# A change to a kernel

A Trainium2 kernel in Tile for eight cores. Each change is traced through the code before it is run; then its result is given, and at the end why.

## The inputs

From the reference program:

~~~python
D_MODEL = 2048
BATCH = 1
SEQ = 256
DEPTH = 1
DEC_BATCH = 1
DEC_SEQ = 256
PAST_LEN = 128
GRID_W = 64
NA_HEADS = 8
NA_HEAD_DIM = 128
NA_WIN_H = 8
NA_WIN_W = 16
MLA_HEADS = 8
Q_LORA = 512
KV_LORA = 512
NOPE_DIM = 128
ROPE_DIM = 64
V_DIM = 128
ROPE_BASE = 10000.0
Q_BLOCK = 128
N_EXPERTS = 16
EC_CAPACITY = 2
EXPERT_FF = 1024
EPS = 1e-6
NA_WIDTH = NA_HEADS * NA_HEAD_DIM
MLA_WIDTH = MLA_HEADS * V_DIM
MIX_WIDTH = NA_WIDTH + MLA_WIDTH
QK_DIM = NOPE_DIM + ROPE_DIM
P_TOTAL = 3 * NA_WIDTH + Q_LORA + KV_LORA + ROPE_DIM
SPLITS = (NA_WIDTH, 2 * NA_WIDTH, 3 * NA_WIDTH, 3 * NA_WIDTH + Q_LORA, 3 * NA_WIDTH + Q_LORA + KV_LORA)
kernel_name = 'hymba_na_mla_expert_choice_encoder'
_drawn_inputs = setup_float32
def setup_float32(seed: int = 0) -> dict:
    key = jax.random.key(0)
    ks = jax.random.split(key, 24)
    f32 = jnp.float32
    L = DEPTH
    def nrm(k, shape, fan_in):
        return jax.random.normal(k, shape, f32) * (fan_in ** -0.5)
    def gain(k, shape):
        return 1.0 + 0.05 * jax.random.normal(k, shape, f32)
    return {
        'x_prompt': jax.random.normal(ks[0], (BATCH, SEQ, D_MODEL), f32),
        'x_sample': jax.random.normal(ks[1], (DEC_BATCH, DEC_SEQ, D_MODEL), f32),
        'norm1_g': gain(ks[2], (L, D_MODEL)),
        'w_in': nrm(ks[3], (L, D_MODEL, P_TOTAL), D_MODEL),
        'na_q_norm': gain(ks[4], (L, NA_HEAD_DIM)),
        'na_k_norm': gain(ks[5], (L, NA_HEAD_DIM)),
        'na_rpb': 0.02 * jax.random.normal(ks[6], (L, NA_HEADS, 2 * NA_WIN_H - 1, 2 * NA_WIN_W - 1), f32),
        'q_a_norm': gain(ks[7], (L, Q_LORA)),
        'w_q_up': nrm(ks[8], (L, Q_LORA, MLA_HEADS * QK_DIM), Q_LORA),
        'kv_a_norm': gain(ks[9], (L, KV_LORA)),
        'w_kv_up': nrm(ks[10], (L, KV_LORA, MLA_HEADS * (NOPE_DIM + V_DIM)), KV_LORA),
        'mla_qn_norm': gain(ks[11], (L, NOPE_DIM)),
        'mla_qr_norm': gain(ks[12], (L, ROPE_DIM)),
        'mla_kn_norm': gain(ks[13], (L, NOPE_DIM)),
        'mla_kr_norm': gain(ks[14], (L, ROPE_DIM)),
        'na_out_norm': gain(ks[15], (L, NA_WIDTH)),
        'mla_out_norm': gain(ks[16], (L, MLA_WIDTH)),
        'w_out': nrm(ks[17], (L, MIX_WIDTH, D_MODEL), MIX_WIDTH),
        'norm2_g': gain(ks[18], (L, D_MODEL)),
        'w_router': nrm(ks[19], (L, D_MODEL, N_EXPERTS), D_MODEL),
        'w_gate': nrm(ks[20], (L, N_EXPERTS, D_MODEL, EXPERT_FF), D_MODEL),
        'w_up': nrm(ks[21], (L, N_EXPERTS, D_MODEL, EXPERT_FF), D_MODEL),
        'w_down': nrm(ks[22], (L, N_EXPERTS, EXPERT_FF, D_MODEL), EXPERT_FF),
    }
def setup_float32(seed=0):
    import zlib
    import numpy as np
    out = dict(_drawn_inputs(seed))
    spreads = {}
    factors = {'na_rpb': 3.702,
     'mla_qr_norm': 3.684,
     'mla_kr_norm': 3.103,
     'mla_qn_norm': 4.958,
     'mla_kn_norm': 4.629,
     'norm2_g': 2.785}
    for name, (base, spread) in spreads.items():
        noise = np.random.default_rng([zlib.crc32(name.encode()), seed]).standard_normal(out[name].shape)
        drawn = base * np.exp(spread * noise) if base else spread * noise
        out[name] = __import__('jax').numpy.asarray(drawn.astype(out[name].dtype))
    for name, factor in factors.items():
        out[name] = (out[name] * factor).astype(out[name].dtype)
    return out
def setup_inputs():
    return {k: jnp.asarray(v).astype(jnp.bfloat16) for k, v in setup_float32(0).items()}
~~~

## The kernel

This version passes the check below.

~~~python
import numpy as np
from concourse import bass, mybir
CORES = ("core_a", "core_b", "hbm")
F32 = mybir.dt.float32
BF = mybir.dt.bfloat16
F16 = mybir.dt.float16
F32R = mybir.dt.float32r
ACT = mybir.ActivationFunctionType
ALU = mybir.AluOpType
AX = mybir.AxisListType
EPS = 1e-6
GROUPS = [list(range(8))]
KB = 1024
N_C = 15
CHUNK_AT = ([134 + 4 * i for i in range(N_C)] + [54 + 4 * i for i in range(7)] + [82 + 4 * i for i in range(9)]
            + [34, 38] + [42, 46, 50] + [0, 4, 8, 12])
def input_shard_spec():
    return {
        "na_rpb": (None, CORES, None, None),
        "q_a_norm": (None, ("core_b", "hbm")),
        "kv_a_norm": (None, ("core_b", "hbm")),
        "w_q_up": (None, None, CORES),
        "w_kv_up": (None, None, CORES),
        "na_out_norm": (None, CORES),
        "mla_out_norm": (None, CORES),
        "w_out": (None, None, CORES),
        "w_gate": (None, CORES, None, None),
        "w_up": (None, CORES, None, None),
        "w_down": (None, CORES, None, None),
    }
def _tables():
    i = np.arange(256)
    inv = (1.0 / (np.float32(10000.0) ** (np.arange(16, dtype=np.float32) / np.float32(16)))).astype(np.float32)
    ar = (i // 64).astype(np.float32)[:, None] * inv
    ac = (i % 64).astype(np.float32)[:, None] * inv
    tab = np.zeros((128, 256), np.float32)
    for d in range(64):
        a = ar if d < 32 else ac
        j = d % 16
        tab[d] = np.cos(a[:, j])
        tab[64 + d] = np.sin(a[:, j]) * (-1.0 if d % 32 < 16 else 1.0)
    eye = np.eye(128, dtype=np.float32)
    dup = (np.arange(128)[:, None] % 64 == np.arange(128)[None, :] % 64).astype(np.float32)
    rsum = (np.arange(128)[:, None] % 16 == np.arange(16)[None, :]).astype(np.float32)
    slot = (np.arange(128) % 32 + 1).astype(np.float32)[:, None]
    return tab, eye, dup, rsum, slot
def kernel(tc, ins, outs):
    nc = tc.nc
    pid = nc.partition_id()
    tab, eye, dup, rsum, slot = _tables()
    iota = np.tile(np.arange(1, 33, dtype=np.float32)[None], (128, 1))
    half8 = np.zeros((128, 2), np.float32)
    half8[:4, 0] = 1 / 512.0
    half8[4:8, 1] = 1 / 512.0
    d_eye = nc.inline_tensor(eye, name="c_eye")
    cst = np.concatenate([tab, dup, rsum, slot, iota, half8], axis=1)
    d_cst = nc.inline_tensor(np.ascontiguousarray(cst), name="c_cst")
    own = np.zeros((8, 128, 72), np.float32)
    for c in range(8):
        own[c, :, 0] = float(c >= 4)
        own[c, :, 1:65] = tab[:, (c % 4) * 64:(c % 4) * 64 + 64]
        for sx in range(2):
            for e in range(2):
                own[c, sx * 32 + 2 * c + e, 65 + sx * 2 + e] = 1.0
    d_own = nc.inline_tensor(own.reshape(8 * 128, 72), name="c_own")
    from contextlib import ExitStack
    with ExitStack() as ctx:
        sb = ctx.enter_context(tc.tile_pool(name="sb", bufs=1))
        ar = ctx.enter_context(tc.tile_pool(name="ar", bufs=1))
        wk = ctx.enter_context(tc.tile_pool(name="wk", bufs=3))
        def at(off, shape, dt, name, bufs=1):
            return ar.tile(shape, dt, name=name, tag=name, offset=int(off * KB), bufs=bufs)
        psp = ctx.enter_context(tc.tile_pool(name="ps", bufs=8, space=bass.MemoryType.PSUM))
        dr = ctx.enter_context(tc.tile_pool(name="dr", bufs=1, space=bass.MemoryType.DRAM))
        def ps(shape=(128, 512), dt=F32, name="ps"):
            return psp.tile(list(shape), dt, name=name, tag="ps")
        V, S, G, T = nc.vector, nc.scalar, nc.gpsimd, nc.tensor
        mm = T.matmul
        def rsq(out, in_, scale=1.0, bias=0.0):
            S.activation(out=out, in_=in_, func=ACT.Ln, scale=scale, bias=bias)
            S.activation(out=out, in_=out, func=ACT.Exp, scale=-0.5)
        S.preload_act_table_set("natural_log_exp_and_others")
        DEP = mybir.DependencyInfo(mybir.DependencyClass.Sync, mybir.DependencyReason.DATA)
        ORD = mybir.DependencyInfo(mybir.DependencyClass.NoSync, mybir.DependencyReason.DATA)
        pin = tc.keep_in_program_order
        win = ins["w_in"][0].rearrange("(k p) n -> p k n", p=128)
        wl = at(54, [128, 16, 128], BF, "wl")
        wpe = at(74, [128, 16, 64], BF, "wpe")
        wqkv = at(34, [128, 3, 16, 128], BF, "wqkv")
        x = at(178, [128, 4, 2048], BF, "x")
        eyef = sb.tile([128, 128], F32, name="eyef")
        gre = sb.tile([18, 128], BF, name="gre")
        grr = sb.tile([2, 128], BF, name="grr")
        grn = sb.tile([22, 128], BF, name="grn")
        S.dma_start(out=gre[0:16], in_=ins["norm1_g"][0].rearrange("(k p) -> k p", p=128))
        G.dma_start(out=eyef[:], in_=d_eye[:, :])
        nc.sync.dma_start(out=wl[:], in_=win[:, :, bass.ds(pid * 128 + 3072, 128)])
        S.dma_start(out=gre[16:17], in_=ins["q_a_norm"][0:1, :])
        S.dma_start(out=gre[17:18], in_=ins["kv_a_norm"][0:1, :])
        S.dma_start(out=grr[0:1, 0:64], in_=ins["mla_qr_norm"][0:1, :])
        S.dma_start(out=grr[1:2, 0:64], in_=ins["mla_kr_norm"][0:1, :])
        for s, k in enumerate(("x_prompt", "x_sample")):
            xv = ins[k][0].rearrange("(t p) d -> p t d", p=128)
            for t in range(2):
                nc.sync.dma_start(out=x[:, 2 * s + t], in_=xv[:, t])
        eyeb = sb.tile([128, 128], BF, name="eyeb")
        V.tensor_copy(out=eyeb[:], in_=eyef[:])
        eyeh = sb.tile([128, 128], F16, name="eyeh")
        V.tensor_copy(out=eyeh[:], in_=eyef[:])
        owt = sb.tile([128, 72], F32, name="owt")
        G.dma_start(out=owt[:], in_=d_own[bass.ds(pid * 128, 128), :])
        cstt = sb.tile([128, 435], F32, name="cstt")
        G.dma_start(out=cstt[:], in_=d_cst[:, :])
        rpbb = at(91.5, [64, 15, 31], BF, "rpbb")
        G.dma_start(out=rpbb[:], in_=ins["na_rpb"][0].rearrange("o a b -> o (a b)").to_broadcast([64, 465]).rearrange("o (a b) -> o a b", b=31))
        flg, tabo = owt[:, 0:1], owt[:, 1:65]
        esel = owt[0:48, 65:69].rearrange("p (s e) -> p s e", s=2)
        tabt, dupt, rsumt = cstt[:, 0:256], cstt[:, 256:384], cstt[:, 384:400]
        slott, iotat, half8t = cstt[:, 400:401], cstt[:, 401:433], cstt[0:8, 433:435]
        nc.sync.dma_start(out=wpe[:], in_=win[:, :, 4096:4160])
        for i in range(3):
            nc.sync.dma_start(out=wqkv[:, i], in_=win[:, :, bass.ds(pid * 128 + 1024 * i, 128)])
        for r, n in ((16, "na_q_norm"), (17, "na_k_norm"), (18, "mla_qn_norm"), (19, "mla_kn_norm"),
                     (20, "na_out_norm"), (21, "mla_out_norm")):
            G.dma_start(out=grn[r:r + 1], in_=ins[n][0:1, :])
        G.dma_start(out=grn[0:16], in_=ins["norm2_g"][0].rearrange("(k p) -> k p", p=128))
        rp = at(94.5, [64, 7, 128], BF, "rp")
        G.memset(rp[:], 0.0)
        G.tensor_copy(out=rp[:, :, 48:79], in_=rpbb[:, 4:11])
        dscr = dr.tile([64 * 896], BF, name="dscr")
        nc.sync.dma_start(out=dscr[:].rearrange("(a b) -> a b", a=64), in_=rp[:].rearrange("p a b -> p (a b)"))
        wq = at(82, [128, 4, 192], BF, "wq")
        nc.sync.dma_start(out=wq[:], in_=ins["w_q_up"][0].rearrange("(k p) n -> p k n", p=128))
        wkv = at(83.5, [128, 4, 256], BF, "wkv")
        nc.sync.dma_start(out=wkv[:], in_=ins["w_kv_up"][0].rearrange("(k p) n -> p k n", p=128))
        bias = at(90.5, [128, 2, 4, 64], BF, "bias")
        for rq in range(4):
            base = (3 - rq) * 128 + 63
            src = bass.AP(tensor=dscr[:].tensor, offset=dscr[:].offset + base, ap=[[895, 64], [128, 4], [1, 64]])
            nc.sync.dma_start(out=bias[(rq % 2) * 64:(rq % 2) * 64 + 64, rq // 2], in_=src)
        wo = at(46, [128, 16, 256], BF, "wo")
        wr = sb.tile([128, 2, 16], BF, name="wr")
        g2o = sb.tile([128, 2], BF, name="g2o")
        onesb = sb.tile([128, 128], BF, name="onesb")
        V.memset(onesb[:], 1.0)
        onesf = sb.tile([128, 128], F32, name="onesf")
        V.memset(onesf[:], 1.0)
        c8 = sb.tile([8, 128], F32, name="c8")
        V.memset(c8[:], 1.0 / 1024)
        wge = [ins["w_gate"][0, e].rearrange("(k p) f -> p k f", p=128) for e in range(2)]
        wue = [ins["w_up"][0, e].rearrange("(k p) f -> p k f", p=128) for e in range(2)]
        wde = [ins["w_down"][0, e].rearrange("(k p) f -> p k f", p=128) for e in range(2)]
        order = [(src[e][:, kq * 2:kq * 2 + 2]) for src in (wge, wue) for kq in range(8) for e in range(2)]
        order += [wde[e][:, kq:kq + 1] for kq in range(8) for e in range(2)]
        stream = []
        prev = []
        def push(count):
            for _ in range(count):
                n = len(stream)
                if n >= len(order):
                    return
                src = order[n]
                t = ar.tile([128, 2048], BF, name="wch", tag="wch%d" % n, offset=CHUNK_AT[n % len(CHUNK_AT)] * KB)
                i = nc.sync.dma_start(out=t[:].rearrange("p (k f) -> p k f", f=src.shape[2]), in_=src)
                if len(prev) >= 2:
                    tc.add_manual_dep(i.ins, prev[-2].ins.name, DEP, reason="pace")
                if prev:
                    tc.add_manual_dep(i.ins, prev[-1].ins.name, ORD, reason="order")
                prev.append(i)
                stream.append(t)
        gsw = grr[:, 64:128].rearrange("o (a b c) -> o a b c", a=2, b=2)
        gsr = grr[:, 0:64].rearrange("o (a b c) -> o a b c", a=2, b=2)
        g1c = sb.tile([128, 18], F32, name="g1c")
        g1b = g1c[:, 0:16].unsqueeze(2).to_broadcast([128, 16, 128])
        g1b6 = g1c[:, 0:16].unsqueeze(2).to_broadcast([128, 16, 64])
        lhi = wl
        llo = at(58, [128, 16, 128], BF, "llo")
        gl = sb.tile([128, 1], F32, name="gl")
        ssq = sb.tile([128, 4], F32, name="ssq")
        junk = at(70, [128, 2048], BF, "junk")
        xT = at(0, [128, 16, 512], BF, "xT")
        grc = sb.tile([128, 2], F32, name="grc")
        tk = sb.tile([128, 64], F32, name="tk")
        phi = at(62, [128, 16, 128], BF, "phi")
        plo = at(66, [128, 16, 128], BF, "plo")
        payf = at(78, [128, 512], F32, "payf")
        pay = payf[:].bitcast(BF)
        lfs = {}
        def lf_mul(i):
            lfs[i] = at(118, [128, 4, 128], F32, "f5", 2)
            V.tensor_tensor(out=lfs[i][:], in0=wl[:, 4 * i:4 * i + 4], in1=g1b[:, 4 * i:4 * i + 4], op=ALU.mult)
            S.copy(out=lhi[:, 4 * i:4 * i + 4], in_=lfs[i][:])
        def lf_lo(i):
            V.tensor_tensor(out=llo[:, 4 * i:4 * i + 4], in0=lfs[i][:], in1=lhi[:, 4 * i:4 * i + 4], op=ALU.subtract)
        xps = {}
        def x_tr(t):
            for h in range(2):
                p = ps((128, 8, 128), BF)
                for kk in range(8):
                    T.transpose(p[:, kk], x[:, t, (h * 8 + kk) * 128:(h * 8 + kk + 1) * 128], eyeb[:])
                xps[t, h] = p
        def x_ev(t):
            S.copy(out=xT[:, 0:8, t * 128:(t + 1) * 128], in_=xps[t, 0][:])
            V.tensor_copy(out=xT[:, 8:16, t * 128:(t + 1) * 128], in_=xps[t, 1][:])
        def pf_mul(i):
            lfs[i] = at(118, [128, 8, 64], F32, "f5", 2)
            ks = slice(8 * i, 8 * i + 8)
            V.tensor_tensor(out=lfs[i][:], in0=wpe[:, ks], in1=g1b6[:, ks], op=ALU.mult)
            S.copy(out=phi[:, ks, 0:64], in_=lfs[i][:])
        def pf_lo(i):
            ks = slice(8 * i, 8 * i + 8)
            V.tensor_tensor(out=plo[:, ks, 0:64], in0=lfs[i][:], in1=phi[:, ks, 0:64], op=ALU.subtract)
        lat_ps = [ps((128, 256)) for _ in range(2)]
        def lat(s, hl):
            w = (lhi, llo)[hl]
            for k in range(16):
                mm(lat_ps[s][:], lhsT=w[:, k], rhs=xT[:, k, s * 256:(s + 1) * 256],
                   start=hl == 0 and k == 0, stop=hl == 1 and k == 15)
        def payload(s):
            a = slice(s * 256, (s + 1) * 256)
            b = slice(512 + s * 256, 512 + (s + 1) * 256)
            V.tensor_scalar(out=pay[:, a], in0=lat_ps[s][:], scalar1=gl[:], scalar2=None, op0=ALU.mult)
            V.scalar_tensor_tensor(out=pay[:, b], in0=lat_ps[s][:], scalar=gl[:], in1=pay[:, a], op0=ALU.mult, op1=ALU.subtract)
        E3 = {mybir.EngineType.PE, mybir.EngineType.DVE, mybir.EngineType.Activation}
        with tc.manual_schedule(engines=E3):
            p = ps((128, 18), BF)
            T.transpose(p[:], gre[:], eyeb[:18, :18])
            V.tensor_copy(out=g1c[:], in_=p[:])
            lf_mul(0)
            lf_mul(1)
            lf_lo(0)
            x_tr(0)
            x_tr(1)
            x_tr(2)
            lf_mul(2)
            lf_lo(1)
            x_ev(0)
            lf_mul(3)
            x_ev(1)
            lf_lo(2)
            lf_lo(3)
            for t in range(2):
                S.activation(out=junk[:], in_=x[:, t], func=ACT.Square, accum_out=ssq[:, t:t + 1])
            lat(0, 0)
            x_tr(3)
            lat(0, 1)
            x_ev(2)
            x_ev(3)
            lat(1, 0)
            lat(1, 1)
            for b in range(2):
                V.tensor_copy(out=gsw[:, :, b], in_=gsr[:, :, 1 - b])
            pf_mul(0)
            pf_mul(1)
            pf_lo(0)
            pf_lo(1)
            V.tensor_tensor(out=gl[:], in0=g1c[:, 17:18], in1=g1c[:, 16:17], op=ALU.subtract)
            V.scalar_tensor_tensor(out=gl[:], in0=gl[:], scalar=flg, in1=g1c[:, 16:17], op0=ALU.mult, op1=ALU.add)
            payload(0)
            for i in range(2):
                for t in (phi, plo):
                    tv = t[:, 8 * i:8 * i + 8].rearrange("p k (h a b c) -> p k h a b c", h=2, a=2, b=2)
                    for b in range(2):
                        for a in range(2):
                            G.tensor_copy(out=tv[:, :, 1, a, b], in_=tv[:, :, 0, a, 1 - b])
            xTo = at(76, [128, 16, 64], BF, "xTo")
            V.tensor_copy(out=xTo[:], in_=xT[:, :, bass.ds(pid * 64, 64)])
            gw = wqkv[:].bitcast(F16)
            def gw_act(i, ks):
                for k in ks:
                    S.activation(out=gw[:, i, k], in_=wqkv[:, i, k], func=ACT.Copy, scale=g1c[:, k:k + 1])
            gw_act(0, range(16))
            payload(1)
            lsq = at(122, [128, 512], BF, "b5", 2)
            for s in range(2):
                S.activation(out=lsq[:, s * 256:(s + 1) * 256], in_=lat_ps[s][:], func=ACT.Square)
            p = ps((128, 2), BF)
            T.transpose(p[:], grr[:], eyeb[:2, :2])
            V.tensor_copy(out=grc[:], in_=p[:])
            V.tensor_scalar(out=tk[:], in0=tabo, scalar1=grc[:, 1:2], scalar2=None, op0=ALU.mult)
            kp = ps((128, 64))
            n = 0
            for w in (phi, plo):
                for k in range(16):
                    mm(kp[:], lhsT=w[:, k], rhs=xTo[:, k], start=n == 0, stop=n == 31)
                    n += 1
            p = ps((1, 512))
            mm(p[:], lhsT=onesb[:, 0:1], rhs=lsq[:], start=True, stop=True)
            pay2 = at(112.5, [1, 512], F32, "pay2")
            S.copy(out=pay2[:], in_=p[:])
            S.activation(out=junk[:], in_=x[:, 3], func=ACT.Square, accum_out=ssq[:, 3:4])
            kpt = sb.tile([128, 64], F32, name="kpt")
            V.tensor_tensor(out=kpt[:], in0=kp[:], in1=tk[:], op=ALU.mult)
            kps = sb.tile([64, 64], F32, name="kps")
            S.activation(out=kps[:], in_=kp[0:64], func=ACT.Square, scale=0.125)
            for t in range(2, 4):
                S.activation(out=junk[:], in_=x[:, t], func=ACT.Square, accum_out=ssq[:, t:t + 1])
            for i in (1, 2):
                V.tensor_tensor(out=gw[:, i], in0=wqkv[:, i], in1=g1b, op=ALU.mult)
            raws, qk, sqs = [], [], []
            def na_proj(i):
                raw = ps()
                for k in range(16):
                    mm(raw[:], lhsT=gw[:, i, k], rhs=xT[:, k], start=k == 0, stop=k == 15)
                raws.append(raw)
            na_proj(0)
            na_proj(1)
            ms1 = sb.tile([128, 4], F32, name="ms1")
            V.tensor_scalar(out=ms1[:], in0=ssq[:], scalar1=1.0 / 2048, scalar2=EPS, op0=ALU.mult, op1=ALU.add)
            p = ps((1, 512))
            for t in range(4):
                mm(p[:, t * 128:(t + 1) * 128], lhsT=ms1[:, t:t + 1], rhs=eyef[:], start=True, stop=True)
            eps1 = at(114.5, [1, 512], BF, "eps1")
            V.tensor_scalar(out=eps1[:], in0=p[:], scalar1=EPS, scalar2=None, op0=ALU.mult)
            eps1o = sb.tile([1, 64], BF, name="eps1o")
            V.tensor_copy(out=eps1o[:], in_=eps1[:, bass.ds(pid * 64, 64)])
            kd = ps((128, 64))
            mm(kd[:], lhsT=dupt, rhs=kpt[:], start=True, stop=True)
            pvT = ps()
            for k in range(16):
                mm(pvT[:], lhsT=gw[:, 2, k], rhs=xT[:, k], start=k == 0, stop=k == 15)
            km = ps((128, 64))
            mm(km[:], lhsT=onesf[0:64, :], rhs=kps[:], start=True, stop=False)
            mm(km[:], lhsT=onesb[0:1, :], rhs=eps1o[:], start=False, stop=True)
            kr = sb.tile([128, 64], F32, name="kr")
            rsq(kr[:], km[:])
            r1 = sb.tile([128, 4], F32, name="r1")
            rsq(r1[:], ms1[:])
            vT = at(118, [128, 512], F32, "f5", 2)
            V.tensor_copy(out=vT[:], in_=pvT[:])
            kpay = at(80, [128, 64], F32, "kpay")
            V.tensor_tensor(out=kpay[:], in0=kd[:], in1=kr[:], op=ALU.mult)
        lallf = at(16, [128, 8, 512], F32, "lall")
        lall = lallf[:].bitcast(BF)
        kall = at(32, [128, 8, 64], F32, "kall")
        lss = at(110.5, [8, 512], F32, "lss")
        with tc.collective(replica_groups=GROUPS, shared_outs=[lallf[:], lss[:], kall[:]], sems=3) as cc:
            i0 = cc.remote_dma_broadcast_einops(lallf[:], payf[:], remote_sem=cc.sems[0], repeat="R p f -> S p R f")
            i1 = cc.remote_dma_broadcast_einops(lss[:], pay2[:], remote_sem=cc.sems[1], repeat="R p f -> S (R p) f")
            i2 = cc.remote_dma_broadcast_einops(kall[:], kpay[:], remote_sem=cc.sems[2], repeat="R p f -> S p R f")
            cc.wait_inc(cc.sems[0], i0, acquire=[lallf[:]])
            cc.wait_inc(cc.sems[1], i1, acquire=[lss[:]])
            cc.wait_inc(cc.sems[2], i2, acquire=[kall[:]])
        xres = sb.tile([128, 2, 512], BF, name="xres")
        pin(G.tensor_copy(out=xres[:], in_=xT[:, bass.ds(pid * 2, 2), :]))
        gc = sb.tile([128, 22], F32, name="gc")
        p = ps((128, 22), BF)
        pin(T.transpose(p[:], grn[:], eyeb[:22, :22]))
        pin(V.tensor_copy(out=gc[:], in_=p[:]))
        tq = sb.tile([128, 256], F32, name="tq")
        pin(G.tensor_scalar(out=tq[:], in0=tabt, scalar1=grc[:, 0:1], scalar2=None, op0=ALU.mult))
        half8b = sb.tile([8, 2], BF, name="half8b")
        pin(V.tensor_copy(out=half8b[:], in_=half8t))
        eselb = sb.tile([48, 2, 2], BF, name="eselb")
        pin(V.tensor_copy(out=eselb[:], in_=esel))
        onesr = sb.tile([128, 128], F32R, name="onesr")
        pin(V.tensor_copy(out=onesr[:], in_=onesf[:]))
        for h in range(2):
            b = bias[h * 64:h * 64 + 64].rearrange("p q r c -> p (q r) c")
            pin(G.affine_select(out=b[:, :, 0:48], in_=b[:, :, 0:48], pattern=[[0, 8], [1, 48]], compare_op=ALU.is_ge,
                            fill=-1e30, base=8, channel_multiplier=-1))
            pin(G.affine_select(out=b[:, :, 16:64], in_=b[:, :, 16:64], pattern=[[0, 8], [-1, 48]], compare_op=ALU.is_ge,
                            fill=-1e30, base=7 - 16, channel_multiplier=1))
        wqp = at(85.5, [128, 4, 128], BF, "wqp")
        pin(G.tensor_copy(out=wqp[:, :, 0:64], in_=wq[:, :, 128:192]))
        wv = wqp[:].rearrange("p k (h a b c) -> p k h a b c", h=2, a=2, b=2)
        for b in range(2):
            for a in range(2):
                pin(G.tensor_copy(out=wv[:, :, 1, a, b], in_=wv[:, :, 0, a, 1 - b]))
        push(N_C)
        nc.sync.dma_start(out=wo[:], in_=ins["w_out"][0].rearrange("(k p) n -> p k n", p=128))
        nc.sync.dma_start(out=wr[:], in_=ins["w_router"][0, bass.ds(pid * 256, 256), :].rearrange("(h p) e -> p h e", p=128))
        nc.sync.dma_start(out=g2o[:], in_=ins["norm2_g"][0, bass.ds(pid * 256, 256)].rearrange("(h p) -> p h", p=128))
        push(7)
        def nsq(raw, dt, scale, K=128):
            sq = at(92.5 if dt == BF else 94.5, [K, 512], dt, "sqb" if dt == BF else "sqf", 2)
            S.activation(out=sq[:], in_=raw[0:K], func=ACT.Square, scale=scale)
            return sq
        def nmm(sq, ones, epsrow, K=128):
            m = ps()
            mm(m[:], lhsT=ones[0:K, :], rhs=sq[:], start=True, stop=False)
            mm(m[:], lhsT=onesb[0:1, :], rhs=epsrow[:], start=False, stop=True)
            return m
        def nrr(m):
            rr = at(98.5, [128, 512], F32, "rr", 2)
            rsq(rr[:], m[:])
            return rr
        def nfin(raw, gain, rr, out):
            V.scalar_tensor_tensor(out=out, in0=raw[:], scalar=gain, in1=rr[:], op0=ALU.mult, op1=ALU.mult)
        def soft(sp, biased, scale):
            nm = wk.tile([128, 2], F32, name="nm", tag="nm")
            e = at(108.5, [128, 2, 256], F16, "e", 2)
            sm = wk.tile([128, 2], F32, name="sm", tag="sm")
            if biased:
                sc = at(102.5, [128, 2, 256], F32, "sc", 2)
                V.scalar_tensor_tensor(out=sc[:], in0=sp[:], scalar=scale, in1=bias[:].rearrange("p q r c -> p q (r c)"),
                                       op0=ALU.mult, op1=ALU.add)
                V.tensor_reduce(out=nm[:], in_=sc[:], axis=AX.X, op=ALU.max, negate=True)
                src, k = sc, 1.0
            else:
                V.tensor_reduce(out=nm[:], in_=sp[:], axis=AX.X, op=ALU.max, negate=True)
                V.tensor_scalar(out=nm[:], in0=nm[:], scalar1=scale, scalar2=None, op0=ALU.mult)
                src, k = sp, scale
            for q in range(2):
                S.activation(out=e[:, q], in_=src[:, q], func=ACT.Exp, bias=nm[:, q:q + 1], scale=k, accum_out=sm[:, q:q + 1])
            V.reciprocal(out=sm[:], in_=sm[:])
            for q in range(2):
                V.tensor_scalar(out=e[:, q], in0=e[:, q], scalar1=sm[:, q:q + 1], scalar2=None, op0=ALU.mult)
            return e
        def trans(e):
            tp = ps((128, 2, 2, 128), F16)
            for q in range(2):
                for kt in range(2):
                    T.transpose(tp[:, kt, q], e[:, q, kt * 128:(kt + 1) * 128], eyeh[:])
            pT = at(106.5, [128, 2, 256], F16, "pT", 2)
            V.tensor_copy(out=pT[:], in_=tp[:].rearrange("p a q c -> p a (q c)"))
            return pT
        def pv_mm(op, vt, pT, s):
            for kt in range(2):
                mm(op[:, s * 256:(s + 1) * 256], lhsT=vt[:, 2 * s + kt], rhs=pT[:, kt], start=kt == 0, stop=kt == 1)
        def o_fin(op, gcol, o_sb, ssrow):
            sq = at(122, [128, 512], BF, "b5", 2)
            S.activation(out=sq[:], in_=op[:], func=ACT.Square)
            V.tensor_scalar(out=o_sb, in0=op[:], scalar1=gcol, scalar2=None, op0=ALU.mult)
            p = ps((1, 512))
            mm(p[:], lhsT=onesb[:, 0:1], rhs=sq[:], start=True, stop=True)
            S.copy(out=ssrow, in_=p[:])
        def up(wts, base):
            out = ps()
            n = 0
            for k in range(4):
                for h in range(2):
                    mm(out[:], lhsT=wts(k), rhs=lall[:, base + k, h * 512:(h + 1) * 512], start=n == 0, stop=n == 7)
                    n += 1
            return out
        ona = at(124, [128, 512], F16, "ona")
        omla = at(125, [128, 512], F16, "omla")
        ossn = at(126, [1, 512], F32, "ossn")
        ossm = at(128, [1, 512], F32, "ossm")
        ossall = [at(130 + 2 * i, [8, 512], F32, "ossall%d" % i) for i in range(2)]
        with tc.manual_schedule(engines={mybir.EngineType.PE}):
            for i in range(2):
                sqs.append(nsq(raws[i], BF, 128 ** -0.5))
            for i in range(2):
                m = nmm(sqs[i], onesb, eps1)
                o = at(87.5 + i, [128, 512], F16, "qkna%d" % i)
                nfin(raws[i], gc[:, 16 + i:17 + i], nrr(m), o[:])
                qk.append(o)
            lssb = sb.tile([8, 512], BF, name="lssb")
            V.tensor_copy(out=lssb[:], in_=lss[:])
            qn = up(lambda k: wq[:, k, 0:128], 0)
            sq_qn = nsq(qn, F32R, 128 ** -0.5)
            eps2 = []
            for i in range(2):
                D = ps((1, 512))
                mm(D[:], lhsT=half8b[:, i:i + 1], rhs=lssb[:], start=True, stop=False)
                mm(D[:], lhsT=onesb[0:1, 0:1], rhs=eps1[:], start=False, stop=True)
                ee = at(115.5 + i, [1, 512], BF, "eps2%d" % i)
                V.tensor_scalar(out=ee[:], in0=D[:], scalar1=EPS, scalar2=None, op0=ALU.mult)
                eps2.append(ee)
            vna = at(89.5, [128, 4, 128], F16, "vna")
            pv = ps((128, 4, 128))
            for t in range(4):
                T.transpose(pv[:, t], vT[:, t * 128:(t + 1) * 128], eyef[:])
            es = []
            for s in range(2):
                sp = ps((128, 2, 256))
                for q in range(2):
                    t = 2 * s + q
                    mm(sp[:, q], lhsT=qk[0][:, t * 128:(t + 1) * 128], rhs=qk[1][:, s * 256:(s + 1) * 256], start=True, stop=True)
                es.append(soft(sp, True, 128 ** -0.5))
            for t in range(4):
                S.activation(out=vna[:, t], in_=pv[:, t], func=ACT.Copy, scale=r1[:, t:t + 1])
            kn = up(lambda k: wkv[:, k, 0:128], 4)
            sq_kn = nsq(kn, F32R, 128 ** -0.5)
            qkT = at(34, [128, 2, 512], F32, "qkT")
            qkP = at(38, [128, 2, 512], F32, "qkP")
            G.tensor_copy(out=qkP[:, 1].rearrange("p (r i) -> p r i", r=8), in_=kall[:])
            nfin(qn, gc[:, 18:19], nrr(nmm(sq_qn, onesr, eps2[0])), qkT[:, 0])
            qp = up(lambda k: wqp[:, k], 0)
            sq_qp = nsq(qp, F32R, 0.125, 64)
            nfin(kn, gc[:, 19:20], nrr(nmm(sq_kn, onesr, eps2[1])), qkT[:, 1])
            opn = ps()
            pv_mm(opn, vna, trans(es[0]), 0)
            qpr = nrr(nmm(sq_qp, onesr, eps2[0], 64))
            qpt = at(118, [128, 512], F32, "f5", 2)
            V.tensor_tensor(out=qpt[:].rearrange("p (s i) -> p s i", s=2), in0=qp[:].rearrange("p (s i) -> p s i", s=2),
                            in1=tq[:].unsqueeze(1).to_broadcast([128, 2, 256]), op=ALU.mult)
            V.tensor_tensor(out=qkP[:, 0], in0=qpt[:], in1=qpr[:], op=ALU.mult)
            pv_mm(opn, vna, trans(es[1]), 1)
            o_fin(opn, gc[:, 20:21], ona[:], ossn[:])
            Dv = ps((128, 4))
            for t in range(4):
                mm(Dv[:, t:t + 1], lhsT=lss[:, t * 128:(t + 1) * 128], rhs=half8t[:, 1:2], start=True, stop=True)
            rkv = sb.tile([128, 4], F32, name="rkv")
            V.scalar_tensor_tensor(out=rkv[:], in0=ms1[:], scalar=EPS, in1=Dv[:], op0=ALU.mult, op1=ALU.add)
            rsq(rkv[:], rkv[:])
            vm = at(86.5, [128, 4, 128], F16, "vm")
            pvm = ps((128, 4, 128))
            def vm_mm(t):
                n = 0
                for k in range(4):
                    for h in range(2):
                        mm(pvm[:, t], lhsT=lall[:, 4 + k, h * 512 + t * 128:h * 512 + (t + 1) * 128], rhs=wkv[:, k, 128:256],
                           start=n == 0, stop=n == 7)
                        n += 1
                S.activation(out=vm[:, t], in_=pvm[:, t], func=ACT.Copy, scale=rkv[:, t:t + 1])
            vm_mm(0)
            vm_mm(1)
            es = []
            for s in range(2):
                sp = ps((128, 2, 256))
                for q in range(2):
                    t = 2 * s + q
                    ks = slice(s * 256, (s + 1) * 256)
                    mm(sp[:, q], lhsT=qkT[:, 0, t * 128:(t + 1) * 128], rhs=qkT[:, 1, ks], start=True, stop=False)
                    mm(sp[:, q], lhsT=qkP[:, 0, t * 128:(t + 1) * 128], rhs=qkP[:, 1, ks], start=False, stop=True)
                es.append(soft(sp, False, 192 ** -0.5))
            vm_mm(2)
            vm_mm(3)
            opm = ps()
            for s in range(2):
                pv_mm(opm, vm, trans(es[s]), s)
            o_fin(opm, gc[:, 21:22], omla[:], ossm[:])
        oall = [at(8 * i, [128, 8, 512], F16, "oall%d" % i) for i in range(2)]
        rns = []
        for i, (o_, ss_) in enumerate(((ona, ossn), (omla, ossm))):
            with tc.collective(replica_groups=GROUPS, shared_outs=[oall[i][:], ossall[i][:]], sems=2) as cc:
                i1 = cc.remote_dma_broadcast_einops(ossall[i][:], ss_[:], remote_sem=cc.sems[1], repeat="R p f -> S (R p) f")
                i0 = cc.remote_dma_broadcast_einops(oall[i][:], o_[:], remote_sem=cc.sems[0], repeat="R p f -> S p R f")
                cc.wait_inc(cc.sems[0], i0, acquire=[oall[i][:]])
                cc.wait_inc(cc.sems[1], i1, acquire=[ossall[i][:]])
        push(11)
        wr2 = sb.tile([128, 2, 16], F32, name="wr2")
        pin(G.tensor_tensor(out=wr2[:], in0=wr[:], in1=g2o[:].unsqueeze(2).to_broadcast([128, 2, 16]), op=ALU.mult))
        tA = at(42, [128, 2, 512], F32, "tA")
        hT = at(20, [128, 2, 512], F32, "hT")
        hTb = at(24, [128, 2, 512], BF, "hTb")
        g2f = sb.tile([128, 2], F32, name="g2f")
        pin(G.tensor_copy(out=g2f[:], in_=g2o[:]))
        lp = ps((16, 512))
        hs = ps((1, 512))
        with tc.manual_schedule(engines={mybir.EngineType.PE}):
            for i in range(2):
                acc = []
                if i == 1:
                    m = ps()
                    mm(m[:], lhsT=c8[:], rhs=ossall[i][:], start=True, stop=True)
                for h in range(2):
                    a = ps()
                    for k in range(8):
                        mm(a[:], lhsT=wo[:, i * 8 + k, h * 128:(h + 1) * 128], rhs=oall[i][:, k], start=k == 0, stop=k == 7)
                    acc.append(a)
                    if i == 0 and h == 0:
                        m = ps()
                        mm(m[:], lhsT=c8[:], rhs=ossall[i][:], start=True, stop=True)
                rn = at(18, [128, 512], F32, "rn%d" % i)
                V.tensor_scalar(out=rn[:], in0=m[:], scalar1=EPS, scalar2=None, op0=ALU.add)
                rsq(rn[:], rn[:])
                for h in range(2):
                    t1 = at(118, [128, 512], F32, "f5", 2)
                    V.tensor_tensor(out=t1[:], in0=acc[h][:], in1=rn[:], op=ALU.mult)
                    if i == 0:
                        G.tensor_tensor(out=tA[:, h], in0=t1[:], in1=xres[:, h], op=ALU.add)
                    else:
                        V.tensor_tensor(out=hT[:, h], in0=t1[:], in1=tA[:, h], op=ALU.add)
            hTg = at(118, [128, 2, 512], BF, "f5", 2)
            for h in range(2):
                hsq = at(122, [128, 512], BF, "b5", 2)
                S.activation(out=hsq[:], in_=hT[:, h], func=ACT.Square)
                S.activation(out=hTg[:, h], in_=hT[:, h], func=ACT.Copy, scale=g2f[:, h:h + 1])
                G.tensor_copy(out=hTb[:, h], in_=hT[:, h])
                mm(lp[:], lhsT=wr2[:, h], rhs=hT[:, h], start=h == 0, stop=h == 1)
                mm(hs[:], lhsT=onesb[:, 0:1], rhs=hsq[:], start=h == 0, stop=h == 1)
        lpay = at(28, [16, 512], F32, "lpay")
        V.tensor_copy(out=lpay[:], in_=lp[:])
        hpay = at(30, [1, 512], F32, "hpay")
        S.copy(out=hpay[:], in_=hs[:])
        hown = at(26, [128, 4, 256], BF, "hown")
        hp = ps((128, 4, 256), BF)
        for t in range(4):
            for h in range(2):
                T.transpose(hp[:, t, h * 128:(h + 1) * 128], hTg[:, h, t * 128:(t + 1) * 128], eyeb[:])
        S.copy(out=hown[:], in_=hp[:])
        lpall = at(32, [128, 512], F32, "lpall")
        hsall = at(16, [8, 512], F32, "hsall")
        hall = at(0, [128, 8, 1024], BF, "hall")
        with tc.collective(replica_groups=GROUPS, shared_outs=[lpall[:], hsall[:], hall[:]], sems=3) as cc:
            i0 = cc.remote_dma_broadcast_einops(lpall[:], lpay[:], remote_sem=cc.sems[0], repeat="R p f -> S (R p) f")
            i1 = cc.remote_dma_broadcast_einops(hsall[:], hpay[:], remote_sem=cc.sems[1], repeat="R p f -> S (R p) f")
            i2 = cc.remote_dma_broadcast_einops(hall[:], hown[:].rearrange("p a f -> p (a f)"), remote_sem=cc.sems[2], repeat="R p f -> S p R f")
            cc.wait_inc(cc.sems[0], i0, acquire=[lpall[:]])
            cc.wait_inc(cc.sems[1], i1, acquire=[hsall[:]])
            cc.wait_inc(cc.sems[2], i2, acquire=[hall[:]])
        push(3)
        affT = at(20, [48, 256], F32, "affT")
        G.memset(affT[:], 0.0)
        sbf = at(18, [128, 4, 2, 2, 32], BF, "sbf")
        G.memset(sbf[:], 0.0)
        lg_ps = ps((128, 4, 17))
        for t in range(4):
            sl = slice(t * 128, (t + 1) * 128)
            mm(lg_ps[:, t, 0:16], lhsT=lpall[:, sl], rhs=rsumt, start=True, stop=True)
            mm(lg_ps[:, t, 16:17], lhsT=hsall[:, sl], rhs=onesf[0:8, 0:1], start=True, stop=True)
        r2 = sb.tile([128, 4], F32, name="r2")
        V.tensor_scalar(out=r2[:], in0=lg_ps[:, :, 16], scalar1=1.0 / 2048, scalar2=EPS, op0=ALU.mult, op1=ALU.add)
        rsq(r2[:], r2[:])
        aff = sb.tile([128, 4, 16], F32, name="aff")
        V.tensor_tensor(out=aff[:], in0=lg_ps[:, :, 0:16], in1=r2[:].unsqueeze(2).to_broadcast([128, 4, 16]), op=ALU.mult)
        mx = sb.tile([128, 4], F32, name="mx")
        V.tensor_reduce(out=mx[:], in_=aff[:], axis=AX.X, op=ALU.max)
        V.tensor_tensor(out=aff[:], in0=aff[:], in1=mx[:].unsqueeze(2).to_broadcast([128, 4, 16]), op=ALU.subtract)
        last_exp = S.activation(out=aff[:], in_=aff[:], func=ACT.Exp)
        pre = S.preload_act_table_set("silu_and_others")
        tc.add_manual_dep(pre.ins, last_exp.ins.name, ORD, reason="order")
        V.tensor_reduce(out=mx[:], in_=aff[:], axis=AX.X, op=ALU.add)
        V.reciprocal(out=mx[:], in_=mx[:])
        V.tensor_tensor(out=aff[:], in0=aff[:], in1=mx[:].unsqueeze(2).to_broadcast([128, 4, 16]), op=ALU.mult)
        at_ps = ps((48, 256))
        for t in range(4):
            s, q = t // 2, t % 2
            mm(at_ps[s * 32:s * 32 + 16, q * 128:(q + 1) * 128], lhsT=aff[:, t], rhs=eyef[:], start=True, stop=True)
        for s in range(2):
            (S.copy if s else V.tensor_copy)(out=affT[s * 32:s * 32 + 16], in_=at_ps[s * 32:s * 32 + 16])
        work = at(21, [48, 256], F32, "work")
        cur = affT
        m8 = sb.tile([48, 8], F32, name="m8")
        for it in range(4):
            V.max(out=m8[:], in_=cur[:])
            V.match_replace(out=work[:], in_to_replace=m8[:], in_values=cur[:], imm_value=-1.0)
            cur = work
        mask = at(22, [48, 256], F32, "mask")
        V.tensor_scalar(out=mask[:], in0=work[:], scalar1=-1.0, scalar2=None, op0=ALU.is_equal)
        posf = at(23, [48, 256], F32, "posf")
        V.tensor_tensor_scan(out=posf[:], data0=mask[:], data1=mask[:], initial=0.0, op0=ALU.add, op1=ALU.bypass)
        posb = sb.tile([48, 256], BF, name="posb")
        V.tensor_tensor(out=posb[:], in0=posf[:], in1=mask[:], op=ALU.mult)
        posd = dr.tile([48 * 256], BF, name="posd")
        G.dma_start(out=posd[:].rearrange("(a b) -> a b", a=48), in_=posb[:])
        ow_ps = ps((128, 4, 2))
        for t in range(4):
            s, q = t // 2, t % 2
            mm(ow_ps[:, t], lhsT=posb[:, q * 128:(q + 1) * 128], rhs=eselb[:, s], start=True, stop=True)
        ow = sb.tile([128, 4, 2], F32, name="ow")
        V.tensor_copy(out=ow[:], in_=ow_ps[:])
        for s in range(2):
            V.tensor_tensor(out=sbf[:, 2 * s:2 * s + 2, :, s], in0=iotat.unsqueeze(1).unsqueeze(1).to_broadcast([128, 2, 2, 32]),
                            in1=ow[:, 2 * s:2 * s + 2].unsqueeze(3).to_broadcast([128, 2, 2, 32]), op=ALU.is_equal)
        xeT = at(30, [128, 16, 128], BF, "xeT")
        for k4 in range(4):
            p = ps((128, 4, 128))
            for kk in range(4):
                k = k4 * 4 + kk
                for s in range(2):
                    for q in range(2):
                        t = 2 * s + q
                        o = t * 256 + (k % 2) * 128
                        mm(p[:, kk].rearrange("p (e s j) -> p e s j", e=2, s=2)[:, :, s], lhsT=hall[:, k // 2, o:o + 128], rhs=sbf[:, t, :, s],
                           start=q == 0, stop=q == 1)
            (S.copy if k4 % 2 else V.tensor_copy)(out=xeT[:, k4 * 4:k4 * 4 + 4], in_=p[:])
        push(4)
        gu = [[ps() for _ in range(2)] for _ in range(2)]
        def gu_mm(m, kq, nhs):
            ch = stream[m * 16 + kq * 2:m * 16 + kq * 2 + 2]
            for kk in range(2):
                k = kq * 2 + kk
                for nh in nhs:
                    for e in range(2):
                        mm(gu[m][nh][e * 64:(e + 1) * 64], lhsT=xeT[:, k, e * 64:(e + 1) * 64],
                           rhs=ch[e][:, kk * 1024 + nh * 512:kk * 1024 + (nh + 1) * 512], start=k == 0, stop=k == 15)
        hid = at(26, [128, 1024], BF, "hid")
        hidT = at(22, [128, 8, 128], BF, "hidT")
        def hid_mul(nh):
            V.scalar_tensor_tensor(out=hid[:, nh * 512:(nh + 1) * 512], in0=gu[1][nh][:], scalar=slv[:, 0:1], in1=sgs[nh][:],
                                   op0=ALU.mult, op1=ALU.mult)
        def hid_tr(nh):
            p = ps((128, 4, 128), BF)
            for kk in range(4):
                T.transpose(p[:, kk], hid[:, (nh * 4 + kk) * 128:(nh * 4 + kk + 1) * 128], eyeb[:])
            (V.tensor_copy if nh else S.copy)(out=hidT[:, nh * 4:nh * 4 + 4], in_=p[:])
        for kq in range(8):
            gu_mm(0, kq, (0, 1))
            push(2)
            if kq == 1:
                sf = at(28, [128, 4, 128], F32, "sf")
                G.tensor_copy(out=sf[:], in_=sbf[:].rearrange("p t e s j -> p t (e s j)"))
                og_ps = ps((128, 4, 2))
                for t in range(4):
                    s, q = t // 2, t % 2
                    mm(og_ps[:, t], lhsT=affT[:, q * 128:(q + 1) * 128], rhs=esel[:, s], start=True, stop=True)
                rg = sb.tile([128, 4, 3], F32, name="rg")
                V.tensor_copy(out=rg[:, :, 0], in_=r2[:])
                V.tensor_copy(out=rg[:, :, 1:3], in_=og_ps[:])
                sl_ps = ps((128, 3))
                for t in range(4):
                    mm(sl_ps[:], lhsT=sf[:, t], rhs=rg[:, t], start=t == 0, stop=t == 3)
                slv = sb.tile([128, 2], F32, name="slv")
                V.tensor_copy(out=slv[:, 0:1], in_=sl_ps[:, 0:1])
                V.tensor_copy(out=slv[0:64, 1:2], in_=sl_ps[0:64, 1:2])
                V.tensor_copy(out=slv[64:128, 1:2], in_=sl_ps[64:128, 2:3])
        sgs = []
        for nh in range(2):
            sg = at(118, [128, 512], F32, "f5", 2)
            S.activation(out=sg[:], in_=gu[0][nh][:], func=ACT.Silu, scale=slv[:, 0:1])
            sgs.append(sg)
        with tc.manual_schedule(engines={mybir.EngineType.PE}):
            for kq in range(8):
                gu_mm(1, kq, (0,))
            hid_mul(0)
            for kq in range(8):
                gu_mm(1, kq, (1,))
                if kq == 5:
                    hid_tr(0)
            hid_mul(1)
            dn = [ps() for _ in range(4)]
            ye = at(70, [128, 8, 256], BF, "ye")
            def dn_mm(k, n4):
                ch = stream[32 + k * 2:34 + k * 2]
                for e in range(2):
                    mm(dn[n4][e * 64:(e + 1) * 64], lhsT=hidT[:, k, e * 64:(e + 1) * 64],
                       rhs=ch[e][:, n4 * 512:(n4 + 1) * 512], start=k == 0, stop=k == 7)
            for k in range(5):
                if k == 3:
                    hid_tr(1)
                for n4 in range(4):
                    dn_mm(k, n4)
            for n4 in range(4):
                for k in range(5, 8):
                    dn_mm(k, n4)
                o = ye[:, n4 * 2:n4 * 2 + 2].rearrange("p a b -> p (a b)")
                if n4 % 2 == 0:
                    V.tensor_scalar(out=o, in0=dn[n4][:], scalar1=slv[:, 1:2], scalar2=None, op0=ALU.mult)
                else:
                    S.activation(out=o, in_=dn[n4][:], func=ACT.Copy, scale=slv[:, 1:2])
        P = at(54, [128, 8, 2, 256], BF, "P")
        G.memset(P[:], 0.0)
        pbc = at(62, [128, 8, 256], BF, "pbc")
        for el in range(2):
            for s in range(2):
                a = el * 64 + s * 32
                src = bass.AP(tensor=posd[:].tensor, offset=posd[:].offset + (s * 32 + el) * 256, ap=[[0, 32], [512, 8], [1, 256]])
                i_ = G.dma_start(out=pbc[a:a + 32], in_=src)
                tc.add_manual_dep(i_.ins, prev[-2].ins.name, DEP, reason="late")
                V.tensor_scalar(out=P[a:a + 32, :, s], in0=pbc[a:a + 32], scalar1=slott[a:a + 32], scalar2=None, op0=ALU.is_equal)
        yall = at(74, [128, 8, 256], BF, "yall")
        with tc.collective(replica_groups=GROUPS, shared_outs=[yall[:]], sems=1) as cc:
            i0 = cc.remote_dma_broadcast_einops(yall[:], ye[:], remote_sem=cc.sems[0], rearrange="R p S f -> S p R f")
            cc.wait_inc(cc.sems[0], i0, acquire=[yall[:]])
        oown = at(78, [128, 4, 256], BF, "oown")
        fin = [ps((128, 256)) for _ in range(4)]
        for t in range(4):
            for h in range(2):
                mm(fin[t][:, h * 128:(h + 1) * 128], lhsT=hTb[:, h, t * 128:(t + 1) * 128], rhs=eyeb[:], start=h == 0, stop=False)
        for t in range(4):
            for R in range(8):
                mm(fin[t][:], lhsT=P[:, R, t // 2, (t % 2) * 128:(t % 2) * 128 + 128], rhs=yall[:, R], start=False, stop=R == 7)
            (S.copy if t % 2 else V.tensor_copy)(out=oown[:, t], in_=fin[t][:])
        oat = [at(82 + 4 * t, [128, 8, 256], BF, "oat%d" % t) for t in range(4)]
        with tc.collective(replica_groups=GROUPS, shared_outs=[o[:] for o in oat], sems=4) as cc:
            for t in range(4):
                i0 = cc.remote_dma_broadcast_einops(oat[t][:], oown[:, t], remote_sem=cc.sems[t], repeat="R p f -> S p R f")
                cc.wait_inc(cc.sems[t], i0, acquire=[oat[t][:]])
        for t in range(4):
            dst = outs[t // 2][0, (t % 2) * 128:(t % 2) * 128 + 128, :].rearrange("p (r f) -> p r f", r=8)
            (nc.sync if t % 2 else nc.scalar).dma_start(out=dst, in_=oat[t][:])
~~~

## The check

Each version is built for the chip and then run in the instruction-level simulator with its race detector on. The run must end, and the outputs must be finite and agree with the reference within bounds. A version can fail by a data race, a semaphore race, a deadlock, NaN or inf, wrong values, a read of memory that it has not written, or a refusal by the build. The simulator fills memory that was never written with NaN and refuses most reads of bytes that still belong to an earlier tile. Tile gives a tile its slot at its first write; tiles of one tag take their slots in the order in which the code first writes them, while other ready work may be reordered; a deadlock over slots is found when the kernel is built. The race detector takes semaphore waits and drains, with what follows from them, as order. Queue order serves between TensorE's matmuls and transposes, except in the row-tile case below; on another engine it does not order a compute instruction's write after an earlier compute instruction's read, whatever the distance. It also counts as data races, when nothing orders them, two engines on one PSUM bank and 32-partition quadrant, reads included; two matmuls from different row tiles of one tiling mode into one bank and quadrant; and two Pool instructions in which different Q7 cores both read or both write the same 16 partitions, the cores being counted from each operand's start partition. A wait on an engine's compute instruction covers its earlier compute instructions. Most reads of SBUF or PSUM bytes last written under another tensor's name are refused, padding included.

## Change 1, to the kernel above

~~~diff
--- before.py
+++ after.py
@@ -1,4 +1,6 @@
 import numpy as np
+from concourse.libnrt import PhysicalAddress, logical_to_physical_core_id
+from concourse.kernels.custom_comms.operand import get_peer_info
 from concourse import bass, mybir
 CORES = ("core_a", "core_b", "hbm")
 F32 = mybir.dt.float32
@@ -28,6 +30,10 @@
         "w_up": (None, CORES, None, None),
         "w_down": (None, CORES, None, None),
     }
+def _core(arm, logical):
+    return PhysicalAddress.from_phys(logical_to_physical_core_id(logical, arm.node_id_4), node_id=arm.pa.node_id)
+def _route(arm, src, dst):
+    return get_peer_info(_core(arm, src), _core(arm, dst))
 def _tables():
     i = np.arange(256)
     inv = (1.0 / (np.float32(10000.0) ** (np.arange(16, dtype=np.float32) / np.float32(16)))).astype(np.float32)
@@ -757,9 +763,17 @@
             (S.copy if t % 2 else V.tensor_copy)(out=oown[:, t], in_=fin[t][:])
         oat = [at(82 + 4 * t, [128, 8, 256], BF, "oat%d" % t) for t in range(4)]
         with tc.collective(replica_groups=GROUPS, shared_outs=[o[:] for o in oat], sems=4) as cc:
-            for t in range(4):
-                i0 = cc.remote_dma_broadcast_einops(oat[t][:], oown[:, t], remote_sem=cc.sems[t], repeat="R p f -> S p R f")
-                cc.wait_inc(cc.sems[t], i0, acquire=[oat[t][:]])
+            for arm in tc.SwitchCoreId([mybir.EngineType.Pool]):
+                rank = arm.logical % 8
+                base = arm.logical - rank
+                to = _route(arm, arm.logical, base)
+                for t in range(4):
+                    cc.remote_dma(oat[t][:, rank], oown[:, t], remote_sem=cc.sems[t], pid=to.peer_pid,
+                                  routing_id=to.peer_routing_id, dma_engine_mask=to.peer_dma_mask)
+                if rank == 0:
+                    total = sum(bin(_route(arm, base + r, base).peer_dma_mask).count("1") for r in range(8))
+                    for t in range(4):
+                        cc.wait_inc(cc.sems[t], total, acquire=[oat[t][:]])
         for t in range(4):
             dst = outs[t // 2][0, (t % 2) * 128:(t % 2) * 128 + 128, :].rearrange("p (r f) -> p r f", r=8)
             (nc.sync if t % 2 else nc.scalar).dma_start(out=dst, in_=oat[t][:])
~~~

### Trace

1. The hunks in order.
 - Hunk 1 imports `PhysicalAddress`, `logical_to_physical_core_id` and `get_peer_info`. No buffer is touched.
 - Hunk 2 adds `_core` and `_route`, which compute a core's physical address and the route between two cores. No memory is touched.
 - Hunk 3 replaces, in the last collective, four `remote_dma_broadcast_einops` and four `wait_inc` by a loop over `tc.SwitchCoreId([mybir.EngineType.Pool])`. Each arm issues four `cc.remote_dma` into `oat[t][:, rank]`, and the arm with `rank == 0` alone holds the four `cc.wait_inc`. It touches `oat[0..3]`, `oown` and `cc.sems[0..3]`. The final output DMAs, which read `oat[t][:]`, are unchanged.

2. Hunks 1 and 2: are the new names used as defined? `_route(arm, src, dst)` builds two addresses from `arm.node_id_4` and `arm.pa.node_id`. The fields read later are `peer_pid`, `peer_routing_id` and `peer_dma_mask`. The definitions of these classes are not printed, so their correctness cannot be settled from the page. Nothing printed contradicts them.

3. Shapes of the new copy. `oat[t]` is `[128, 8, 256]` BF, so `oat[t][:, rank]` is `[128, 256]`. `oown` is `[128, 4, 256]` BF, so `oown[:, t]` is `[128, 256]`. Both sides have the same dtype and the same 512 bytes per partition. Dim 0 steps partitions on both sides, and the later dim stays inside the row. The copy is SBUF to SBUF and involves no PSUM. The operand is legal.

4. The loop by hand, with base 0 for logical cores 0 to 7.
 - Arm 0: `rank` 0, `base` 0, route 0 to 0. Four copies go into its own `oat[0..3][:, 0]`.
 - Arm 3: `rank` 3, `base` 0, route 3 to 0. Four copies go into core 0's `oat[0..3][:, 3]`.
 - Arm 7: `rank` 7, route 7 to 0. Four copies go into core 0's `oat[0..3][:, 7]`.
 On core 0, slots 0 to 7 of each `oat[t]` are therefore filled: 8 times 512 bytes, the whole 4 KiB per partition. The column order agrees with the reader's `rearrange("p (r f) -> p r f", r=8)`, since core r holds model columns 256r to 256r+255 as in the old `S p R f` layout. Core 0 receives the full result.

5. Semaphore counts on core 0. `total` sums the bit counts of `peer_dma_mask` for routes from r = 0..7 to core 0. Each sender of chunk t signals `cc.sems[t]`, and each `sems[t]` serves only one chunk. The Trainium skill's DMA page states that a DMA's completion is counted per participating engine, each engine's last write being a strongly ordered increment, so a count equal to the sum over all eight senders means every piece has landed. Whether this `remote_dma` adds exactly one per mask bit is inside the builder and unprinted. The sum is at least formed from the same masks the senders pass, because `_route(arm, base + r, base)` in arm 0 has the same endpoints as `_route(arm, arm.logical, base)` in arm r. A mixed wait does not arise: no chunk's increments reach another chunk's semaphore.

6. Can a sender reach core 0 too early, while the bytes at `oat` still belong to weight chunks? The arms still sit inside `tc.collective(... shared_outs=[o[:] for o in oat], sems=4)`, whose entry carries the ready signals that peers wait for. `oat` remains declared in `shared_outs`, so this protection is the same kind as before. How it treats a switch is unprinted. No printed line breaks it.

7. Semaphores on cores 1 to 7. No copy targets them, so their `cc.sems` get no increment from a data copy. The wait is absent as well, because `if rank == 0` is evaluated while the arm is traced and the other arms hold no `wait_inc`. No core waits for an increment that never comes, so no hang follows from this.

8. What do cores 1 to 7 then read? The final loop is outside the switch and has no rank condition:
 `(nc.sync if t % 2 else nc.scalar).dma_start(out=dst, in_=oat[t][:])`.
 It runs on all eight cores. On core 3, for t = 0, it reads all 4 KiB per partition of `oat[0]`. The possible writers of `oat[0]` on core 3 are the removed broadcast, which wrote every core, and the new `remote_dma`, whose destination is always `base`. Core 3's own arm writes core 0's copy. Not one byte of core 3's `oat[0]` is written under that name. The same holds for t = 1, 2, 3 and for cores 1 through 7.

9. What do those bytes hold? `oat[t]` sits at 82 + 4t, so the four tiles span 82 to 98 KiB. `CHUNK_AT` places chunks at `[82 + 4 * i for i in range(9)]`, list indices 22 to 30. Chunk 22 lies at 82, 23 at 86, 24 at 90 and 25 at 94. With 41 offsets in the list and 48 chunks in all, indices 41 to 47 wrap to the first offsets, 134 and up, so 82 to 98 is not refilled. On cores 1 to 7 these bytes were last written as `wch` weights. The check refuses most reads of bytes last written under another tensor's name. Had the tile's slot been wiped at its start instead, the read would meet never-written memory.

10. Could another line close it? The `acquire=[oat[t][:]]` exists only in the arm of rank 0, and an acquire is a wait and moves no data. `shared_outs` declares the tiles and copies nothing. The output tensors carry no sharding in `input_shard_spec`, which lists inputs only, so the printed code does not show whether outputs of cores other than 0 are compared. That matters for wrong values, yet the refused read itself happens at the DMA, before any comparison.

11. Remaining places. `oown[:, t]` is written by ScalarE or VectorE before the copy in program order, and Tile tracks that dependence as with the broadcast. The arms write disjoint slots of core 0's `oat`, so no two writes overlap there. Space is unchanged, since no tile is added. The output DMAs on core 0 read after the waits with their acquires.

12. Weighing. Core 0's result appears complete. On cores 1 to 7 the unconditional output DMAs read 16 KiB per partition of `oat` that nothing has written under that name, on every schedule. The doubt is whether the simulator or the comparison looks at those cores, since a design that fills only rank 0 suggests that only rank 0's output counts. The forecast is a refusal of the read of stale chunk bytes.

Verdict before the run: it reads memory that it has not written, or goes out of bounds (chance of passing: 27 in 100).

### Result

The version read memory that it had not written, or went out of bounds.

~~~text
concourse.bass_interp.WorkerFailure: Worker process crashed during simulation: 2 (exit code 1), 3 (exit code 1), 4 (exit code 1), 5 (exit code 1), 6 (exit code 1), 7 (exit code 1), 8 (exit code 1)
Worker 2 raised RuntimeError: Attempt to read data for sbuf tensor oat0_1519 (id: 209) accessed memory that's potentially conflicting with
- wch_910 (line 169, id: 139)
(The other workers' errors are in this exception's `raised`, and on stderr.)
~~~

## Trying a fix

Steps 8 and 9 found this fault. Workers 2 to 8 are cores 1 to 7; worker 2 stops where its output DMA reads `oat0_1519` (id 209), unwritten there and still overlapping `wch_910` (id 139). The repair tried here confines the output reads to rank 0, the only core that the gather fills.

~~~diff
--- before.py
+++ after.py
@@ -775,5 +775,7 @@
                     for t in range(4):
                         cc.wait_inc(cc.sems[t], total, acquire=[oat[t][:]])
-        for t in range(4):
-            dst = outs[t // 2][0, (t % 2) * 128:(t % 2) * 128 + 128, :].rearrange("p (r f) -> p r f", r=8)
-            (nc.sync if t % 2 else nc.scalar).dma_start(out=dst, in_=oat[t][:])
+        for arm in tc.SwitchCoreId([mybir.EngineType.Activation]):
+            if arm.logical % 8 == 0:
+                for t in range(4):
+                    dst = outs[t // 2][0, (t % 2) * 128:(t % 2) * 128 + 128, :].rearrange("p (r f) -> p r f", r=8)
+                    nc.scalar.dma_start(out=dst, in_=oat[t][:])
~~~

Only rank 0 now reads `oat`, and its reads still depend on the four acquired counts, so the refused access disappears from cores 1 to 7. The join of the first switch pads their counts, so none should hang. All four output DMAs move to the scalar queue to keep the switch on one engine. The main risk is that the check also compares the outputs of cores 1 to 7, which are now unwritten; the builder's treatment of the second switch is a smaller one. Chance of passing: 52 in 100.

The patched version was refused by the build.

~~~text
ValueError: tc.Switch: instruction I-9641 in arm block tile_context_88_test_kernel_switch_I-3830_b511 runs on engine SP, outside the dispatch set Activation — the engine would bypass the arms and this work would never execute. Add SP to the index dict, or move the work out of the Switch.
~~~

### A second try, on top of the first

The run does not reach the first fault: the cause stands untested, and the patch fell short. The build refuses the new `tc.SwitchCoreId([mybir.EngineType.Activation])`, because instruction I-9641 in one of its arms runs on SP, outside the dispatch set. The arm as written issues only `nc.scalar.dma_start`, so the SP instruction is likely one that Tile adds around these DMAs; the message does not print it. An engine outside the set would bypass the arms and never execute that work. The message offers two remedies: adding SP, or moving the work out. Moving the DMAs out would let cores 1 to 7 read unwritten `oat` again. SP therefore has to join the set, and with it the original alternation between `nc.sync` and `nc.scalar` can return.

~~~diff
--- before.py
+++ after.py
@@ -775,7 +775,7 @@
                     for t in range(4):
                         cc.wait_inc(cc.sems[t], total, acquire=[oat[t][:]])
-        for arm in tc.SwitchCoreId([mybir.EngineType.Activation]):
+        for arm in tc.SwitchCoreId([mybir.EngineType.SP, mybir.EngineType.Activation]):
             if arm.logical % 8 == 0:
                 for t in range(4):
                     dst = outs[t // 2][0, (t % 2) * 128:(t % 2) * 128 + 128, :].rearrange("p (r f) -> p r f", r=8)
-                    nc.scalar.dma_start(out=dst, in_=oat[t][:])
+                    (nc.sync if t % 2 else nc.scalar).dma_start(out=dst, in_=oat[t][:])
~~~

Both engines that issue output DMAs now take the switch, so I-9641 lies inside the dispatch set, and cores 1 to 7 still read no byte of `oat`. A further added instruction on another engine could be refused in the same way. The larger risk is hidden so far: the check may compare outputs of cores 1 to 7, which nothing writes, and the count from the masks is unproved. Together these make the outcome about even. Chance of passing: 46 in 100.

The patched version passed the check.

The pass confirms that only rank 0's `oat` need be read, and that the check accepts outputs left unwritten on ranks 1 to 7. It was not run on a chip. The patch cures the fault and keeps the gather; it gives up those ranks' outputs. The second try's reading of I-9641 as an instruction that Tile adds is a guess: that try also put the odd output DMAs back on `nc.sync`, so the run shows only that the two changes together sufficed.

## Why change 1 failed

The deciding rule comes from the check's text: most reads of SBUF or PSUM bytes last written under another tensor's name are refused, and here the output DMAs' reads of `oat` were. `shared_outs` and `acquire` move no data. Before the change the same output lines were protected by the broadcast, which filled `oat` on every core. On a chip the failing version's output DMAs would copy old weights into the outputs of ranks 1 to 7 (not run).

The trace in hindsight. Steps 8 and 9 decided it. Step 9 miscounts: "41 offsets in the list", "indices 41 to 47 wrap". The list holds 15 + 7 + 9 + 2 + 3 + 4 = 40, so chunks 40 to 47 wrap, to 134 through 162. Chunk 22 at 82 stands, so the finding does too.

Steps 5 and 6 rested on unprinted builder behaviour, the count per mask bit and the ready signals. The patched version keeps the same sends and `total`, and its pass settles both for the simulator. Step 7 is right that nothing hangs, but wrong that the wait is absent on cores 1 to 7 of the failing version: their output DMAs stand after the join, where a dependent waits for the largest total of the arms, and the join pads the other arms' count up to it. That wait passes without any data having arrived. Step 10's doubt is settled as well: the check accepts outputs written by rank 0 alone.

To carry over. When an all-core broadcast becomes a gather to one rank, check every later read of the destination: each must sit under the condition that selects the receiving rank, or read only bytes that the other ranks have received or written under that name by some other line, since an acquire or a shared declaration puts no data on the other cores.
